# A change to a kernel

A Trainium2 kernel in raw Bass. Each change is traced through the code before it is run; then its result is given, and at the end why.

## The inputs

From the reference program:

~~~python
D_MODEL = 2048
BATCH = 1
SEQ = 256
DEPTH = 1
D_CONV = D_MODEL // 2
CONV_WIDTH = 3
N_HEADS = 16
N_KV_HEADS = 4
HEAD_DIM = 64
D_ATTN = N_HEADS * HEAD_DIM
D_KV = N_KV_HEADS * HEAD_DIM
WINDOW = 128
BLOCK = 128
ROPE_THETA = 10000.0
N_BRANCH = 2
D_FF = 5632
EPS = 1e-6
SPLIT_SIZES = (D_CONV, D_CONV, D_CONV, D_ATTN, D_KV, D_KV, D_MODEL, D_MODEL)
SPLIT_POINTS = tuple(int(p) for p in np.cumsum(SPLIT_SIZES)[:-1])
D_IN_PROJ = int(sum(SPLIT_SIZES))
D_MIX = D_MODEL
CONV_CH = D_MIX // 2
N_Q_HEADS = (D_MIX - CONV_CH) // HEAD_DIM
N_KV_HEADS_2 = 2
GQA_GROUP = N_Q_HEADS // N_KV_HEADS_2
ATTN_CH = N_Q_HEADS * HEAD_DIM
KV_CH = N_KV_HEADS_2 * HEAD_DIM
IN_COLS = 2 * CONV_CH + ATTN_CH + 2 * KV_CH
CONV_K = 31
ROT_DIM = HEAD_DIM // 4
ROPE_THETA_2 = 500000.0
N_KEYS = 128
N_EXPERTS = N_KEYS * N_KEYS
PEER_HEADS = 8
PEER_KEY_DIM = 256
PEER_HALF = PEER_KEY_DIM // 2
PEER_TOPK = 16
PEER_CHUNK = 128
_drawn_inputs = setup_inputs
def setup_inputs(seed=0):
    out = dict(first_inputs(seed))
    for name, value in second_inputs(seed + 1).items():
        if name != "x":
            out[name + "_2"] = value
    return out
def setup_inputs(seed=0):
    import zlib
    import numpy as np
    out = dict(_drawn_inputs(seed))
    spreads = {}
    factors = {'b_gate': 4.656,
     'sink_logits': 8.0,
     'norm1_g_2': 2.89,
     'conv_ln_g_2': 13.504,
     'conv_ln_b_2': 13.058,
     'q_norm_g_2': 7.602,
     'k_norm_g_2': 8.0,
     'attn_sinks_2': 164.902,
     'conv_dw_b_2': 6.001,
     'norm2_g_2': 5.788}
    for name, (base, spread) in spreads.items():
        noise = np.random.default_rng([zlib.crc32(name.encode()), seed]).standard_normal(out[name].shape)
        drawn = base * np.exp(spread * noise) if base else spread * noise
        out[name] = __import__('jax').numpy.asarray(drawn.astype(out[name].dtype))
    for name, factor in factors.items():
        out[name] = (out[name] * factor).astype(out[name].dtype)
    return out
~~~

## The kernel

This version passes the check below. Parts that the changes do not touch are left out, as marked.

~~~python
from contextlib import ExitStack
import numpy as np
import concourse.bass as bass
from concourse import mybir
F32 = mybir.dt.float32
F32R = mybir.dt.float32r
BF16 = mybir.dt.bfloat16
I32 = mybir.dt.int32
U32 = mybir.dt.uint32
ALU = mybir.AluOpType
ACT = mybir.ActivationFunctionType
AX = mybir.AxisListType
D = 2048
S = 256
EPS = 1e-6
NRAW = 5
NHI = 4
# ... lines 18 to 49 left out
class Engine:
# ... lines 51 to 63 left out
    def do(self, fn, *marks):
        self.wait(*marks)
        self.n += 1
        self.queue.append(lambda e: fn(e).then_inc(self.sem, 1))
        return (self.sem, self.n)
    def dma(self, fn, landing, *marks):
        self.wait(*marks)
        landing[1] += 16
        self.queue.append(lambda e: fn(e).then_inc(landing[0], 16))
        return (landing[0], landing[1])
# ... lines 74 to 80 left out
def _program(nc, a, out, ctx):
    def sem(name):
        return ctx.enter_context(nc.semaphore(name))
    PE, DV, AC, PO, SP = [Engine(sem("s_" + n)) for n in ("pe", "dve", "act", "pool", "sp")]
# ... lines 85 to 95 left out
    SINK = at("SINK", [128, 2, 16])
    QKG = at("QKG", [128, 2, 64])
    SM = at("SM", [128, 256])
# ... lines 99 to 101 left out
    UN = at("UN", [128, 2, D])
    gb_at = base[0]
    GB = at("GB", [128, D])
    RAW = at("RAW", [128, NRAW, 1024])
    HI = at("HI", [128, NHI, 1024], F32R)
    LO = at("LO", [128, NHI, 1024], F32R)
    XX = at("XX", [128, 16, 2, S], F32R)
    XH, XL = XX[:, :, 0, :], XX[:, :, 1, :]
    STAGE = at("STAGE", [128, 16, S], offset=base[0])
    FH = at("FH", [128, 16, S], F32R)
    UF = at("UF", [128, 16, S], offset=base[0])
    FL = at("FL", [128, 16, S], F32R)
# ... lines 114 to 116 left out
    K = 1024
    QT = over("QT", [128, 8, S], 0)
    KT = over("KT", [128, 4, S], 8 * K)
    V1 = over("V1", [128, 2, 256], 12 * K)
    GA = over("GA", [128, 16, S], 14 * K)
    GT = over("GT", [128, 4, S], 30 * K)
    AV = [over(f"AV{i}", [128, 4, S], 4 * K * i) for i in range(2)]
    GV = [over(f"GV{i}", [128, 4, S], 8 * K + 4 * K * i) for i in range(2)]
    GB1 = over("GB1", [128, D], 16 * K)
    JUNK = over("JUNK", [128, 2, 512], 34 * K)
    ZF = [over(f"ZF{i}", [128, 4, S], 24 * K + 4 * K * i) for i in range(2)]
    BF = over("BF", [128, 2, S], 32 * K)
    QT2 = QT
    KT2 = over("KT2", [128, 2, S], 8 * K)
    V2 = over("V2", [128, 2, 128], 10 * K)
    PT2 = over("PT2", [128, 2, 16, 128], 11 * K)
    Z2 = over("Z2", [128, 2, 1280], 11 * K)
    KD2 = over("KD2", [128, 2, 2, 128], 21 * K)
    HP = over("HP", [128, 8, 286], 27 * K)
    SG = over("SG", [128, 4, S], 36 * K)
    SUB = over("SUB", [128, 2, 16, 128], 0)
    KEYT = over("KEYT", [128, 16, 128], 16 * K)
    QH = [over(f"QH{i}", [128, 4, S], 24 * K + 4 * K * i) for i in range(2)]
    CAND = GB[:].rearrange("p (h i k) -> p h i k", i=16, k=16)
    CANE = over("CANE", [128, 2, 16, 16], 32 * K)
    assert arena + 40 * K <= 229344, arena
    TK = over("TK", [128, 3, 384], 34 * K)
    GM = [UN[:].rearrange("p t (k s) -> p (t k) s", s=S), over("GM1", [128, 16, S], 0)[:],
          over("GM2", [128, 16, S], 16 * K)[:]]
    HB = over("HB", [128, 4, S], 32 * K)
    GOH = over("GOH", [128, 2, 4, 3, 32, 2], 36 * K, BF16)
    EQ = over("EQ", [128, 2, 4, 32, 2], 39 * K, BF16)
    OH2 = at("OH2", [128, 2, 4, 128, 2], BF16, offset=gb_at)
    TG = at("TG", [128, 128, 3, 2], BF16, offset=gb_at + 4 * K)
    TR = at("TR", [128, 2, S], offset=gb_at + 6 * K)
    mask1_at = const_at + 4 * CONSTS["mask1"][0]
    BP = at("BP", [128, 2, S], offset=const_at + 4 * CONSTS["mask2"][0])
    TAB = at("TAB", [128, 2, S], BF16, offset=mask1_at)
    KEYS2 = at("KEYS2", [128, 128, 2], BF16, offset=mask1_at + K)
    PS = ctx.enter_context(nc.psum_tensor("PS", [128, 4096], F32))
    def bank(i):
        return PS[:, 512 * i:512 * i + 512]
    def const(name):
        o, n = CONSTS[name]
        return CONST[:, o:o + n]
    def par(name, i, n=1):
        o, _ = PARAMS[name]
        return PAR[:, o + i:o + i + n]
    ident = const("ident")
    def landing(name):
# ... lines 167 to 174 stand in the diff
    xin = a["x"].rearrange("(t p) d -> p t d", p=128)
    m_x = [SP.dma(lambda e, t=t: e.dma_start(RES[:, t, :], xin[:, t, :]), l_xt[t]) for t in range(2)]
    m_ident = SP.dma(lambda e: e.dma_start(CONST[:, 0:128], a["consts"][:, 0:128]), l_ident)
    m_gb = SP.dma(lambda e: e.dma_start(GB[:], rows(a["norms"][0])), l_gb)
    m_const = PO.dma(lambda e: e.dma_start(CONST[:, 128:N_CONST], a["consts"][:, 128:N_CONST]), l_const, m_gb)
    m_par = PO.dma(lambda e: e.dma_start(PAR[:], a["params"]), l_par, m_gb)
    for dst, src in ((SINK[:, 0, :], rows(a["sinks"][0])), (SINK[:, 1, :], rows(a["sinks"][1])),
                     (QKG[:, 0, :], rows(a["qkg"][0])), (QKG[:, 1, :], rows(a["qkg"][1])),
                     (POSI[:], a["pos"])):
        m_small = PO.dma(lambda e, dst=dst, src=src: e.dma_start(dst, src), l_small)
    units = []
    def add_units(name, groups, width=512):
        w = a[name]
        for g in groups:
            for u in range(w.shape[1]):
                units.append((w[g, u], w.shape[3]))
    add_units("w_in", [6, 7, 8, 2, 4, 0, 3, 5, 1, 9, 10, 11, 12])
    add_units("w_out_a", range(4))
    for g in range(4):
        add_units("w_in", [13 + g])
        add_units("w_o_attn", [g])
    add_units("w_mix_out", range(4))
    thirds = [range(0, 4), range(4, 8), range(8, 11)]
    for th in thirds:
        for q in th:
            add_units("ffn_w_up", [2 * q, 2 * q + 1, 22 + 2 * q, 23 + 2 * q])
# ... lines 201 to 209 stand in the diff
    add_units("peer_w_q", range(4))
    order = [("up", 0), ("up", 1), ("up", 2), ("down", 1), ("down", 0), ("down", 2)]
    order += [(d, c) for c in range(3, 8) for d in ("up", "down")]
    for way, c in order:
        if way == "up":
            if c < 3:
                add_units("peer_ut", range(4 * c, 4 * c + 4))
            else:
                add_units("peer_ut_rest", range(8 * (c - 3), 8 * (c - 3) + 8))
            continue
        for g in range(4):
            units.extend((a["peer_v"][g, 8 * c + u], 1024) for u in range(8))
    landed, hi_done, lo_done, mm_done = [], [], [], []
    def prepare(n):
        while len(hi_done) <= min(n, len(units) - 1):
            i = len(hi_done)
            while len(landed) <= min(i + NRAW - 1, len(units) - 1):
                j = len(landed)
                free = [hi_done[j - NRAW], lo_done[j - NRAW]] if j >= NRAW else None
                src, w = units[j]
                landed.append(SP.dma(lambda e, j=j, src=src, w=w: e.dma_start(RAW[:, j % NRAW, 0:w], src),
                                     l_raw[j % NRAW], free))
            w = units[i][1]
            raw, hi, lo = RAW[:, i % NRAW, 0:w], HI[:, i % NHI, 0:w], LO[:, i % NHI, 0:w]
            used = mm_done[i - NHI] if i >= NHI else None
            hi_done.append(AC.do(lambda e, raw=raw, hi=hi: e.activation(hi, raw, ACT.Copy), landed[i], used))
            lo_done.append(DV.do(lambda e, raw=raw, hi=hi, lo=lo: e.tensor_tensor(
                lo, raw, hi.bitcast(F32), ALU.subtract), hi_done[i], landed[i], used))
    background = []
    beside = []
    evacuations = []
    rate = [1]
    owed = [0]
    def advance(gens):
        while gens:
            try:
                next(gens[0])
                return
            except StopIteration:
                gens.pop(0)
    def step():
        advance(evacuations)
        advance(beside)
        owed[0] += rate[0]
        while owed[0] >= 1:
            owed[0] -= 1
            advance(background)
    def pause(n):
        for _ in range(n):
            yield
    def together(*gens):
        gens = list(gens)
        while gens:
            for g in gens[:]:
                try:
                    next(g)
                except StopIteration:
                    gens.remove(g)
            yield
    def settle():
        while evacuations:
            advance(evacuations)
    def flush():
        settle()
        while background or beside:
            advance(background)
            advance(beside)
    groups = [0]
    acc_free = [None, None]
    def product(by_token, nk, xh, xl, ready, k0=0, width=512):
        pair = groups[0] % 2
        groups[0] += 1
        banks = [bank(2 * pair), bank(2 * pair + 1)]
        for u in range(nk // 2):
            if u == 3:
                settle()
            i = len(mm_done)
            prepare(i + LOOK)
            hi = HI[:, i % NHI, 0:2 * width].rearrange("p (k n) -> p k n", k=2)
            lo = LO[:, i % NHI, 0:2 * width].rearrange("p (k n) -> p k n", k=2)
            first, last = u == 0, u == nk // 2 - 1
            def fn(e, u=u, hi=hi, lo=lo, first=first, last=last):
                if by_token:
                    for t in range(2):
                        o = banks[t][:, 0:width]
                        for k in range(2):
                            x, y = (z[:, k0 + 2 * u + k, 128 * t:128 * t + 128] for z in (xh, xl))
                            f, l = first and k == 0, last and k == 1
                            e.matmul(o, x, hi[:, k, :], start=f, stop=False, skip_group_check=True)
                            e.matmul(o, x, lo[:, k, :], start=False, stop=False, skip_group_check=True)
                            m = e.matmul(o, y, hi[:, k, :], start=False, stop=l, skip_group_check=True)
                    return m
                for c in range(width // 128):
                    o = banks[c // 2][:, 256 * (c % 2):256 * (c % 2) + 256]
                    for k in range(2):
                        x, y = (z[:, k0 + 2 * u + k, :] for z in (xh, xl))
                        h, w = (z[:, k, 128 * c:128 * c + 128] for z in (hi, lo))
                        f, l = first and k == 0 and c % 2 == 0, last and k == 1 and c % 2 == 1
                        e.matmul(o, h, x, start=f, stop=False, skip_group_check=True)
                        e.matmul(o, h, y, start=False, stop=False, skip_group_check=True)
                        m = e.matmul(o, w, x, start=False, stop=l, skip_group_check=True)
                return m
            mm_done.append(PE.do(fn, hi_done[i], lo_done[i], acc_free[pair] if first else None,
                                 ready(k0 + 2 * u + 1)))
            step()
        return pair, banks, mm_done[-1]
    sum_free = {}
    def product_both(ready, dst, rest, free):
        pair = groups[0] % 2
        groups[0] += 1
        halves = PS[:, 1024 * pair:1024 * pair + 1024].rearrange("p (c h s) -> p c h s", c=2, h=2)
        for u in range(4):
# ... lines 322 to 326 left out
            lo = LO[:, i % NHI, :].rearrange("p (k n) -> p k n", k=4)
            def fn(e, u=u, hi=hi, lo=lo):
                for c in range(2):
# ... lines 330 to 334 left out
                    for k in range(4):
                        m = e.matmul(o[:, 0:S], lo[:, k, w], XH[:, 4 * u + k, :], start=False, stop=u == 3 and k == 3,
                                     skip_group_check=True)
# ... lines 338 to 343 left out
        acc_free[pair] = sum_free[id(rest)] = m_sum = DV.do(lambda e: e.tensor_tensor(
            dst, halves[:, :, 0, :], rest[:], ALU.add), m, m_rest, free())
# ... lines 346 to 348 left out
    t_free = [None] * 4
    held = set()
    def spare():
        while t_next[0] % 4 in held:
            t_next[0] += 1
        i = t_next[0] % 4
        t_next[0] += 1
        return i, bank(4 + i), t_free[i]
    def rstd(ss, inv_n, v, y, m):
        m1 = DV.do(lambda e: e.tensor_scalar(v, ss, inv_n, EPS, ALU.mult, ALU.add), m)
        m2 = DV.do(lambda e: e.reciprocal(y, v), m1)
        m2 = AC.do(lambda e: e.activation(y, y, ACT.Sqrt), m2)
        m3 = DV.do(lambda e: e.tensor_tensor(ss, y, y, ALU.mult), m2)
        m4 = DV.do(lambda e: e.scalar_tensor_tensor(out=ss, in0=ss, scalar=-0.5, in1=v, op0=ALU.mult, op1=ALU.mult),
                   m3)
        return DV.do(lambda e: e.scalar_tensor_tensor(out=y, in0=ss, scalar=1.5, in1=y, op0=ALU.add, op1=ALU.mult),
                     m4)
# ... lines 366 to 375 left out
    def scale_of_both(m):
        ss, v, y1, y2, y = (SM[:, 232 + at:232 + at + n] for at, n in ((0, 4), (4, 2), (6, 2), (8, 2), (10, 2)))
        parts = SM[:, 0:32].rearrange("p (k x) -> p k x", k=2)[:, :, 0:8].rearrange("p k (t g) -> p k t g", t=2)
        m = DV.do(lambda e: e.tensor_reduce(ss.rearrange("p (k t) -> p k t", k=2), parts, AX.X, ALU.add), m)
        m1 = m = rstd(ss[:, 0:2], 1.0 / D, v, y1, m)
# ... lines 381 to 384 left out
    def scale_of(parts, m):
        ss, v, y = SM[:, 8:10], SM[:, 10:12], SM[:, 12:14]
# ... lines 387 to 395 left out
    def normed(scale_and_mark, gb, m_g, free, m_id=None):
# ... lines 397 to 423 left out
    def split(dh, dl, src, *m):
        mh = AC.do(lambda e: e.activation(dh, src, ACT.Copy), *m)
        ml = DV.do(lambda e: e.tensor_tensor(dl, src, dh.bitcast(F32), ALU.subtract), mh, *m)
        return [mh, ml]
# ... lines 428 to 551 left out
    x_ready, m_un, m_un_read = normed(scale_of(1, m_ssq[0]), GB, m_gb, None, m_ident)
    m_gb_read = m_un
    un = UN[:].rearrange("p t d -> p (t d)")
# ... lines 555 to 559 left out
    def rope(dst, src, t, nh, m):
# ... lines 561 to 563 left out
        before = m_rope[-1] if m_rope else None
        m1 = DV.do(lambda e: e.tensor_tensor(dst, src, c, ALU.mult), m, m_un_read, m_const)
        m2 = DV.do(lambda e: e.tensor_tensor(w[:, :, 0:32], src[:, :, 32:64],
                                             s[:, :, 0:32].to_broadcast([128, nh, 32]), ALU.mult), before)
        m3 = DV.do(lambda e: e.tensor_tensor(w[:, :, 32:64], src[:, :, 0:32],
# ... lines 569 to 571 left out
    for g in range(2):
        pair, banks, m = product(True, 16, XH, XL, x_ready)
        free = []
# ... lines 575 to 578 left out
        acc_free[pair] = free
    pair, banks, m = product(True, 16, XH, XL, x_ready)
    free = []
    for t in range(2):
        r, w = rope(k_tok[:, t, :, 0:64], banks[t][:, 0:256].rearrange("p (h d) -> p h d", d=64), t, 4, m)
        m_rope.append(DV.do(lambda e, t=t: e.tensor_copy(k_tok[:, t, :, 64:128], k_tok[:, t, :, 0:64]), w))
        free += [r, AC.do(lambda e, t=t, b=banks[t]: e.activation(V1[:, t, :], b[:, 256:512], ACT.Copy), m, r)]
    acc_free[pair] = free
# ... lines 587 to 591 left out
    CT = GB[:, 0:1024].rearrange("p (c s) -> p c s", c=4)
    PR = GB[:, 1024:2048].rearrange("p (c s) -> p c s", c=4)
    def taps(dst, src, w, c, m):
# ... lines 595 to 600 left out
    for half in range(2):
        pair, banks, m = product(False, 16, XH, XL, x_ready)
        acc_free[pair] = m_ct = [AC.do(lambda e, i=i, b=banks[i]: e.activation(CT[:, 2 * i:2 * i + 2, :], two(b),
                                                                              ACT.Copy), m, m_y) for i in range(2)]
        pair, banks, m = product(False, 16, XH, XL, x_ready)
        acc_free[pair] = m_pr = [DV.do(lambda e, i=i, b=banks[i]: e.tensor_tensor(
            PR[:, 2 * i:2 * i + 2, :], two(b), CT[:, 2 * i:2 * i + 2, :], ALU.mult), m, m_ct, m_y) for i in range(2)]
        m_cv = []
        for c in range(4):
            ct = 4 * half + c
            m1 = AC.do(lambda e, c=c, ct=ct: e.activation(CT[:, c, :], PR[:, c, :], ACT.Copy,
                                                          scale=par("cw1", 3 * ct + 1)), m_pr, m_par)
            m_cv.append(taps(CT[:, c, :], PR[:, c, :], "cw1", ct, m1))
        pair, banks, m = product(False, 16, XH, XL, x_ready)
        acc_free[pair] = m_b = [DV.do(lambda e, i=i, b=banks[i]: e.tensor_tensor(
            CT[:, 2 * i:2 * i + 2, :], two(b), CT[:, 2 * i:2 * i + 2, :], ALU.mult), m, m_cv) for i in range(2)]
# ... lines 617 to 619 left out
    m_gb = SP.dma(lambda e: e.dma_start(GB[:], rows(a["norms"][1])), l_gb, m_y)
    def gate(dst, g, banks, m, off, *more):
        return [AC.do(lambda e, c=c: e.activation(dst[:, c, :], two(banks[c // 2])[:, c % 2, :], ACT.Sigmoid,
                                                  bias=par("bg", off + 4 * g + c)), m, m_par, *more)
                for c in range(4)]
    m_ga = []
    for g in range(4):
        pair, banks, m = product(False, 16, XH, XL, x_ready)
        acc_free[pair] = gate(GA[:, 4 * g:4 * g + 4, :], g, banks, m, 0)
        m_ga.append(acc_free[pair])
    m_ya = []
    for g in range(4):
        pair, banks, m = product(False, 8, FH, FL, lambda k: y_conv[(k - 8) // 4], k0=8)
        acc_free[pair] = [DV.do(lambda e, i=i, b=banks[i], d=GA[:, 4 * g + 2 * i:4 * g + 2 * i + 2, :]:
                                e.tensor_tensor(d, two(b), d, ALU.mult), m, m_ga[g]) for i in range(2)]
        m_ya.append(acc_free[pair])
# ... lines 636 to 638 left out
    for g in range(4):
        pair, banks, m = product(False, 16, XH, XL, x_ready)
        m_g = gate(GT[:], g, banks, m, 16, m_gt)
        acc_free[pair] = m_g
        if g == 3:
            m_x_read = m
        if g == 0:
            flush()
            m_x = SP.dma(lambda e: e.dma_start(RES[:], xin), l_x, box1["sc_free"])
        pair, banks, m = product(False, 8, FH, FL, lambda k: [box1[0], box1[1]])
        m_1 = [DV.do(lambda e, i=i, b=banks[i]: e.tensor_tensor(GT[:, 2 * i:2 * i + 2, :], two(b),
                                                                GT[:, 2 * i:2 * i + 2, :], ALU.mult), m, m_g)
               for i in range(2)]
        acc_free[pair] = m_1
        d = GA[:, 4 * g:4 * g + 4, :]
        m_gt = DV.do(lambda e, d=d: e.tensor_tensor(d, d, GT[:], ALU.add), m_1, m_ya[g])
        m_yb.append(m_gt)
        if g == 3:
            for j in range(4):
                mix_ready[j] = split(XH[:, 4 * j:4 * j + 4, :], XL[:, 4 * j:4 * j + 4, :],
                                     GA[:, 4 * j:4 * j + 4, :], m_x_read, m_yb[j])
    m_y_read = mm_done[-1]
    un_free = [box1["pt_read"]]
    def residual(banks, m, g, last, *more):
# ... lines 663 to 665 left out
        for t in range(2):
            d = RES[:, t, 512 * g:512 * g + 512]
            r = DV.do(lambda e, d=d, b=banks[t]: e.tensor_tensor(d, b, d, ALU.add), m, *more)
            marks.append(r)
            if last:
                squares(d, t, g, UN[:, t, 512 * g:512 * g + 512], r, un_free)
        return marks
    m_junk = [None, None]
    def residual_both(banks, m, g, *more):
        c = slice(512 * g, 512 * g + 512)
# ... lines 676 to 680 left out
        for t in range(2):
            r = DV.do(lambda e, t=t: e.tensor_tensor(UN[:, t, c], RES[:, t, c], GB[:, c], ALU.mult), marks[t], m_gb,
                      un_free)
            squares(UN[:, t, c], t, g, UN[:, t, c], r, into=SSG)
        return marks
    for g in range(4):
        pair, banks, m = product(True, 16, XH, XL, lambda k: mix_ready[k // 4])
        acc_free[pair] = residual(banks, m, g, True, m_x)
    m_x_read = mm_done[-1]
    x_ready, m_un, m_un_read = normed(scale_of(4, m_ssq[0]), GB, m_gb, m_x_read)
    m_gb = SP.dma(lambda e: e.dma_start(GB[:], rows(a["norms"][2])), l_gb, m_un)
    un_free.append(m_un_read)
    m_gb1 = SP.dma(lambda e: e.dma_start(GB1[:], rows(a["norms"][3])), l_gb1, mix_ready)
    def centred(dst, z, c0, ms, free, marks, then):
        for b in range(2):
            srcs = [(c, z[:, c, :]) for c in (2 * b, 2 * b + 1)]
            m = ms[b]
            for c, src in srcs:
                m1 = AC.do(lambda e, c=c, src=src: e.activation(dst[:, c, :], src, ACT.Identity,
                                                                bias=par("fb", c0 + c),
                                                                scale=par("fw", 3 * (c0 + c) + 1)), m, free)
            marks += [taps(dst[:, c, :], src, "fw", c0 + c, m1) for c, src in srcs]
            yield
# ... lines 704 to 707 left out
    m_down = m_y_read
    n_ff = 0
    for n, th in enumerate(thirds):
        act_ready = []
        for q in th:
            av, gv = AV[n_ff % 2], GV[n_ff % 2]
            silu = []
            def first(m, av=av, silu=silu):
                silu.append(AC.do(lambda e: e.activation(av[:], av[:], ACT.Silu), m))
            def second(m, av=av, gv=gv, silu=silu, j=4 * (q - th[0]), i=n_ff % 2, act_ready=act_ready, m_down=m_down):
                m = DV.do(lambda e: e.tensor_tensor(gv[:], gv[:], av[:], ALU.mult), m, silu[0])
                ff_free[i] = split(FH[:, j:j + 4, :], FL[:, j:j + 4, :], gv[:], m, m_down)
                act_ready.append(ff_free[i])
            for i, (dst, c0, then) in enumerate(((av, 4 * q, first), (gv, 44 + 4 * q, second))):
                z, marks = ZF[i], []
                ms = [product_both(x_ready, z[:, 2 * b:2 * b + 2, :], BF, lambda i=i: zf_free[i]) for b in range(2)]
                zf_free[i] = marks
                evacuations.append(centred(dst, z, c0, ms, ff_free[n_ff % 2], marks, then))
            n_ff += 1
        for g in range(4):
            pair, banks, m = product(True, 4 * len(th), FH, FL, lambda k: act_ready[k // 4])
            if n == 2:
                acc_free[pair] = residual_both(banks, m, g, m_un)
            else:
                acc_free[pair] = residual(banks, m, g, False, m_un)
        if n == 0:
            m_gb1 = DV.do(lambda e: e.tensor_tensor(GB1[:], GB1[:], GB[:], ALU.mult), m_gb, m_gb1)
        m_down = mm_done[-1]
    m_x_read = m_down
    y1, m_y1, both = scale_of_both(m_ssq[0])
    x_ready, m_un, m_un_read = normed(both, GB1, m_gb1, m_x_read)
# ... lines 739 to 745 stand in the diff
    C2 = float(np.float32(TWO_PI - C1))
    C3 = float(np.float32(TWO_PI - C1 - C2))
    MAGIC = 12582912.0
    m = DV.do(lambda e: e.tensor_copy(SM[:, 14:16], POSI[:]), m_small)
    for t in range(2):
        m = DV.do(lambda e, t=t: e.tensor_scalar(rot[0][:, t, :], const("invf"), SM[:, 14 + t:15 + t], None,
                                                 ALU.mult), m, m_const)
    m = DV.do(lambda e: e.tensor_scalar(rot[1], rot[0], 1.0 / TWO_PI, None, ALU.mult), m)
    m = DV.do(lambda e: e.tensor_scalar(rot[1], rot[1], MAGIC, None, ALU.add), m)
    m = DV.do(lambda e: e.tensor_scalar(rot[1], rot[1], MAGIC, None, ALU.subtract), m)
    for c in (C1, C2, C3):
        m = DV.do(lambda e, c=c: e.scalar_tensor_tensor(out=rot[0], in0=rot[1], scalar=-c, in1=rot[0],
                                                        op0=ALU.mult, op1=ALU.add), m)
    m = DV.do(lambda e: e.tensor_scalar(rot[2], rot[0], float(np.pi / 2), None, ALU.add), m)
    m = DV.do(lambda e: e.tensor_scalar(rot[3], rot[2], float(np.pi), None, ALU.is_gt), m)
    m = DV.do(lambda e: e.scalar_tensor_tensor(out=rot[2], in0=rot[3], scalar=-TWO_PI, in1=rot[2],
                                               op0=ALU.mult, op1=ALU.add), m)
    PI_ = 3.1415925
    m1 = DV.do(lambda e: e.tensor_scalar(rot[0], rot[0], PI_, -PI_, ALU.min, ALU.max), m)
    m2 = DV.do(lambda e: e.tensor_scalar(rot[2], rot[2], PI_, -PI_, ALU.min, ALU.max), m)
# ... lines 766 to 831 stand in the diff
    def causal_pe(c, m_h):
        i, b, fr = spare()
        held.add(i)
        def build(ks):
            made = []
            for k in ks:
                n = diagonals[0] % 16
                diagonals[0] += 1
                made.append((k, n, AC.do(lambda e, k=k, n=n: e.activation(
                    DG[:, n, :], ident, ACT.Copy, scale=par("cw2", 31 * c + k)), dg_read[n])))
            return made
        made = build(range(0, 4))
        for k0 in range(4, 35, 4):
            yield
            now, made = made, build(range(k0, min(k0 + 4, 31)))
            for k, n, m in now:
                dg_read[n] = m = PE.do(lambda e, k=k, n=n: e.matmul(
# ... lines 849 to 920 stand in the diff
    x_ready, m_un, m_un_read = normed(scale_of(4, m_ssq[0]), GB, m_gb, m_x_read)
    NEG = -3.0e38
    chosen = [None, None]
    def best(v, idx, s, m):
        m = DV.do(lambda e: e.max(v[:, 0:8], s), m)
        ma = DV.do(lambda e: e.max_index(idx[:, 0:8], v[:, 0:8], s), m)
        m = DV.do(lambda e: e.match_replace(s, v[:, 0:8], s, NEG), m, ma)
        m = DV.do(lambda e: e.max(v[:, 8:16], s), m)
        return DV.do(lambda e: e.max_index(idx[:, 8:16], v[:, 8:16], s), m, ma)
    last_choice = [None]
    def choose(t, g):
        T = TK[:, t, :]
        dd = T[:, 32 * g:32 * g + 32].rearrange("p (h k) -> p h k", k=16)
        halves = [T[:, 128 * p + 32 * g:128 * p + 32 * g + 32] for p in (1, 2)]
        W = TK[:, 2, :]
        v16, i16, f16 = W[:, 0:64], W[:, 64:128].bitcast(U32), W[:, 128:192]
        vals, cidx, sel = W[:, 192:224], W[:, 224:256].bitcast(U32), W[:, 256:288].bitcast(U32)
        self_, sm = W[:, 288:320], W[:, 352:354]
        f4 = f16.rearrange("p (h s k) -> p h s k", s=2, k=16)
        before = last_choice[0]
        m_i = []
        for i in range(4):
            m_i.append(best(v16[:, 16 * i:16 * i + 16], i16[:, 16 * i:16 * i + 16], SUB[:, t, 4 * g + i, :],
                            [m_sub[t][g], before, m_un]))
            yield
        m = DV.do(lambda e: e.tensor_copy(f16, i16), m_i)
        sh = [128, 16, 16]
        ms = []
        for h in range(2):
            cand = CAND[:, h]
            m_c = DV.do(lambda e, h=h, cand=cand: e.tensor_tensor(
                cand, v16[:, 32 * h:32 * h + 16].unsqueeze(2).to_broadcast(sh),
                v16[:, 32 * h + 16:32 * h + 32].unsqueeze(1).to_broadcast(sh), ALU.add), m_i)
            ms.append(best(vals[:, 16 * h:16 * h + 16], cidx[:, 16 * h:16 * h + 16],
                           cand.rearrange("p i k -> p (i k)"), m_c))
            yield
        v2 = vals.rearrange("p (h k) -> p h k", k=16)
        m1 = DV.do(lambda e: e.tensor_tensor(dd, v2, v2[:, :, 0:1].to_broadcast([128, 2, 16]), ALU.subtract), ms)
        m_dd = m1
        for p, (op, n) in enumerate(((ALU.logical_shift_right, 4), (ALU.bitwise_and, 15))):
            m1 = DV.do(lambda e, op=op, n=n: e.tensor_scalar(sel, cidx, n, None, op), ms, m1)
            m1 = DV.do(lambda e: e.tensor_copy(self_, sel), m1)
            w = self_.unsqueeze(2).to_broadcast([128, 32, 16])
            io = const("iota")[:, 0:16].unsqueeze(1).to_broadcast([128, 32, 16])
            c3 = CANE[:].rearrange("p h k m -> p (h k) m")
            m1 = DV.do(lambda e, w=w, io=io, c3=c3: e.tensor_tensor(c3, io, w, ALU.is_equal), m1)
            m1 = DV.do(lambda e, p=p: e.tensor_tensor(CANE[:], CANE[:], f4[:, :, p, :].unsqueeze(2).to_broadcast(
                [128, 2, 16, 16]), ALU.mult), m1, m)
            m1 = DV.do(lambda e, p=p, c3=c3: e.tensor_reduce(halves[p], c3, AX.X, ALU.add), m1)
            yield
            if p == 0:
                m_e = AC.do(lambda e: e.activation(dd, dd, ACT.Exp), m_dd)
        m_x2 = m1
        m1 = DV.do(lambda e: e.tensor_reduce(sm, dd, AX.X, ALU.add), m_e)
        m1 = DV.do(lambda e: e.reciprocal(sm, sm), m1)
        m_gate = DV.do(lambda e: e.tensor_tensor(dd, dd, sm.unsqueeze(2).to_broadcast([128, 2, 16]), ALU.mult), m1)
# ... lines 977 to 981 left out
    rate[0] = 0.9
    for g in range(4):
        pair, banks, m = product(False, 16, XH, XL, x_ready)
        qh = QH[g % 2]
        acc_free[pair] = m_qh = [AC.do(lambda e, i=i, qh=qh, b=banks[i]: e.activation(
            qh[:, 2 * i:2 * i + 2, :], two(b), ACT.Copy), m, qh_free[g % 2], box2["pt_read"], conv_ready)
            for i in range(2)]
        for t in range(2):
            i, b, fr = spare()
            def fn(e, g=g, t=t, b=b, qh=qh):
                for j in range(4):
                    m = e.matmul(b[:, 128 * j:128 * j + 128], qh[:, j, 128 * t:128 * t + 128], KEYT[:, 4 * g + j, :],
                                 start=True, stop=True, skip_group_check=True)
                return m
            m = PE.do(fn, fr, m_qh, m_keys)
            qh_free[g % 2] = m
            d = SUB[:, t, 4 * g:4 * g + 4, :]
            t_free[i] = AC.do(lambda e, b=b, d=d: e.activation(d, b.rearrange("p (k s) -> p k s", k=4), ACT.Copy), m,
                              conv_ready, box2["pt_read"], box2[1])
            m_sub[t].append(t_free[i])
        if g < 3:
            background.extend(choose(t, g) for t in range(2))
    m_keys_read = m
    background.extend(choose(t, 3) for t in range(2))
    m_tab = []
    def tables():
        turned = []
        for t in range(2):
            i, b, fr = spare()
            def fn(e, t=t, b=b):
                for j in range(3):
                    m = e.transpose(b[:, 128 * j:128 * j + 128], TK[:, t, 128 * j:128 * j + 128], ident)
                return m
            turned.append((i, b, PE.do(fn, fr, chosen)))
        read = [m for _, _, m in turned]
        m_tab.append(DV.do(lambda e: e.tensor_copy(KEYS2[:], const("iota").unsqueeze(2).to_broadcast([128, 128, 2])),
# ... lines 1018 to 1020 left out
        for t, (i, b, _) in enumerate(turned):
            c = slice(128 * t, 128 * t + 128)
            tg = [TG[:, 64 * t:64 * t + 64, n, :] for n in range(3)]
            m1 = DV.do(lambda e, b=b, c=c: e.tensor_copy(TAB[:, 0:2, c], b[:, 128:384].rearrange(
                "p (i s) -> p i s", i=2)), read)
            r1, r2 = two_each(TR[:, 0, c]), two_each(TR[:, 1, c])
            m2 = DV.do(lambda e, b=b, tg=tg: e.tensor_copy(tg[0], two_each(b[:, 0:128])), read)
            m3 = DV.do(lambda e, b=b, tg=tg, r1=r1: e.tensor_tensor(r1, two_each(b[:, 0:128]), tg[0], ALU.subtract),
                       m2)
            m4 = DV.do(lambda e, tg=tg, r1=r1: e.tensor_copy(tg[1], r1), m3)
# ... lines 1031 to 1040 left out
    def gates(r, spread):
# ... lines 1042 to 1058 left out
        for blk in range(32):
# ... lines 1060 to 1064 left out
            if k == 0:
                i, b, fr = spare()
# ... lines 1067 to 1074 left out
            if k:
                src = b.rearrange("p (t k) -> p k t", k=32)
# ... lines 1077 to 1092 left out
    def hidden(c, j, ms, free, act_ready):
        nonlocal hb_free
        m1 = [gelu(HB[:, 2 * i:2 * i + 2, :], ms[i]) for i in range(2)]
# ... lines 1096 to 1098 left out
    def up(c, free, act_ready):
        for j in range(4):
            ms = [product_both(x_ready, HB[:, 2 * i:2 * i + 2, :], BP, lambda: hb_free) for i in range(2)]
# ... lines 1102 to 1124 left out
        rate[0] = 1.15
# ... lines 1126 to 1155 left out
    rate[0] = 1
    down(1, ready[1], split_into(ready[0], GM[2], m_first))
    gm_read[2].extend(ready[0])
    rate[0] = 1.4
# ... lines 1160 to 1162 left out
    rate[0] = 1
# ... lines 1164 to 1168 left out
        free = down(c, ready[c])
    SP.wait(free)
# ... lines 1171 to 1187 left out
def _units(w, width=512, tiles=2):
# ... lines 1189 to 1239 left out
~~~

## The check

Each version is built for the chip and then run in the instruction-level simulator with its race detector on. The run must end, and the outputs must be finite and agree with the reference within bounds. A version can fail by a data race, a semaphore race, a deadlock, NaN or inf, wrong values, a read of memory that it has not written, or a refusal by the build. The simulator fills memory that was never written with NaN and refuses most reads of bytes that still belong to an earlier tile.

## Change 1, to the kernel above

~~~diff
--- before.py
+++ after.py
@@ -167,8 +167,8 @@
         return [sem(name), 0]
     l_x = landing("l_x")
     l_xt = [landing(f"l_x{t}") for t in range(2)]
-    l_ident, l_const, l_par, l_small, l_gb, l_gb1, l_keys, l_out = [landing("l_" + n) for n in (
-        "ident", "const", "par", "small", "gb", "gb1", "keys", "out")]
+    l_ident, l_const, l_par, l_small, l_gb, l_gb1, l_bi, l_gb2, l_keys, l_out = [landing("l_" + n) for n in (
+        "ident", "const", "par", "small", "gb", "gb1", "bi", "gb2", "keys", "out")]
     l_raw = [landing(f"l_raw{i}") for i in range(NRAW)]
     def rows(v, n=128):
         return v.partition_broadcast(n)
@@ -201,9 +201,10 @@
         for g in range(4):
             for u in range(2 * th[0], 2 * th[-1] + 2):
                 units.append((a["ffn_w_down"][g, u], 1024))
+    add_units("w_in_2c", [2, 0])
     add_units("w_in_2q", [0, 1])
     add_units("w_in_2kv", [0], 256)
-    add_units("w_in_2c", [2, 0, 3, 1])
+    add_units("w_in_2c", [3, 1])
     for u0 in (4, 0):
         for g in range(4):
             units.extend((a["w_out_2"][g, u0 + u], 1024) for u in range(4))
@@ -739,7 +740,8 @@
     for q in range(4):
         for t in range(2):
             m_res = scaled(RES, y1, GB, q, t, m_y1, m_gb)
-    m_bi = SP.dma(lambda e: e.dma_start(GB[:, 0:1280], rows(a["b_qkv_2"])), l_gb, m_res)
+    BI = UF[:].rearrange("p c s -> p (c s)")[:, 0:1280]
+    m_bi = PO.dma(lambda e: e.dma_start(BI, rows(a["b_qkv_2"])), l_bi, m_down)
     rot = [ROT[:, i, :].rearrange("p (t f) -> p t f", t=2) for i in range(12)]
     TWO_PI = 2.0 * np.pi
     C1 = 6.28125
@@ -766,66 +768,24 @@
     m_sin = AC.do(lambda e: e.activation(rot[4], rot[0], ACT.Sin), m1)
     m_cos = AC.do(lambda e: e.activation(rot[5], rot[2], ACT.Sin), m2)
     sin2, cos2 = rot[4], rot[5]
-    z_done = [[], []]
     arena_free = [m_un, ff_free]
-    for g in range(3):
-        w = 512 if g < 2 else 256
-        pair, banks, m = product(True, 16, XH, XL, x_ready, width=w)
-        free = []
-        for t in range(2):
-            d = Z2[:, t, 512 * g:512 * g + w]
-            r = DV.do(lambda e, d=d, g=g, w=w, b=banks[t]: e.tensor_tensor(
-                d, b[:, 0:w], GB[:, 512 * g:512 * g + w], ALU.add), m, m_bi, arena_free)
-            free.append(r)
-            z_done[t].append(r)
-        acc_free[pair] = free
-    m_bi_read = free
-    m_qk = []
-    for t in range(2):
-        z = Z2[:, t, 0:1152].rearrange("p (h d) -> p h d", d=64)
-        sq = un[:, 2048 * t:2048 * t + 1152]
-        ss, v, y = (SM[:, 112 + 20 * (3 * t + i):112 + 20 * (3 * t + i) + 18] for i in range(3))
-        m = AC.do(lambda e, t=t, sq=sq: e.activation(sq, Z2[:, t, 0:1152], ACT.Square), z_done[t], m_un_read)
-        m = DV.do(lambda e, sq=sq, ss=ss: e.tensor_reduce(ss, sq.rearrange("p (h d) -> p h d", d=64), AX.X, ALU.add),
-                  m)
-        m = rstd(ss, 1.0 / 64, v, y, m)
-        m = DV.do(lambda e, z=z, y=y: e.tensor_tensor(z, z, y.unsqueeze(2).to_broadcast([128, 18, 64]), ALU.mult), m)
-        m = [DV.do(lambda e, z=z, i=i, lo=lo, n=n: e.tensor_tensor(
-            z[:, lo:lo + n, :], z[:, lo:lo + n, :], QKG[:, i, :].unsqueeze(1).to_broadcast([128, n, 64]), ALU.mult),
-            m, m_small) for i, lo, n in ((0, 0, 16), (1, 16, 2))]
-        r1, r2 = z[:, :, 0:8], z[:, :, 8:16]
-        c, s = (w[:, t, :].unsqueeze(1).to_broadcast([128, 18, 8]) for w in (cos2, sin2))
-        w4 = [un[:, 2048 * t + 1200 + 144 * i:2048 * t + 1344 + 144 * i].rearrange("p (h d) -> p h d", d=8)
-              for i in range(4)]
-        ms = [DV.do(lambda e, o=o, r=r, f=f: e.tensor_tensor(o, r, f, ALU.mult), m, m_sin, m_cos)
-              for o, r, f in ((w4[0], r1, c), (w4[1], r2, s), (w4[2], r2, c), (w4[3], r1, s))]
-        m1 = DV.do(lambda e, r1=r1, w4=w4: e.tensor_tensor(r1, w4[0], w4[1], ALU.subtract), ms)
-        m2 = DV.do(lambda e, r2=r2, w4=w4: e.tensor_tensor(r2, w4[2], w4[3], ALU.add), ms)
-        kz = Z2[:, t, 1024:1152].rearrange("p (k d) -> p k d", k=2)
-        m3 = [DV.do(lambda e, t=t, j=j, kz=kz: e.tensor_copy(KD2[:, t, :, 64 * j:64 * j + 64], kz), m1, m2)
-              for j in range(2)]
-        m4 = AC.do(lambda e, t=t: e.activation(V2[:, t, :], Z2[:, t, 1152:1280], ACT.Copy), z_done[t])
-        m_qk += [m1, m2, m3, m4]
-    box2 = {"sc_free": m_qk, "dst_free": m_down}
-    sc2 = UN[:].rearrange("p t (h k) -> p (t h) k", k=256)
-    background.append(pause(12))
-    background.append(attention(2, Z2[:, :, 0:1024], KD2, V2, QT2, KT2, sc2, PT2, const("mask2"), SINK[:, 1, :], 8,
-                                m_qk, box2, False))
-    rate[0] = 2
     CV = GB[:].rearrange("p (c s) -> p c s", c=8)
     m_pad = DV.do(lambda e: e.memset(HP[:, :, 0:30], 0.0), arena_free)
     m_cv = [None] * 8
-    def causal(cs, m_h):
+    def causal(cs, m_h, taps):
+        n = 0
         for c in cs:
             m_cv[c] = DV.do(lambda e, c=c: e.tensor_scalar(CV[:, c, :], HP[:, c, 0:S], par("cw2", 31 * c),
-                                                           par("cb2", c), ALU.mult, ALU.add), m_h, m_pad, m_bi_read)
+                                                           par("cb2", c), ALU.mult, ALU.add), m_h, m_pad, m_res)
+        yield
         for k in range(1, 31):
             for c in cs:
                 m_cv[c] = DV.do(lambda e, c=c, k=k: e.scalar_tensor_tensor(
                     out=CV[:, c, :], in0=HP[:, c, k:k + S], scalar=par("cw2", 31 * c + k), in1=CV[:, c, :],
                     op0=ALU.mult, op1=ALU.add), m_cv[c])
-            if k % 2 == 0:
-                yield
+                n += 1
+                if n % taps == 0:
+                    yield
     DG = STAGE[:].rearrange("p c s -> p (c s)")[:, 0:2048].rearrange("p (i j) -> p i j", j=128)
     dg_read = [m_down] * 16
     diagonals = [0]
@@ -849,72 +809,141 @@
                     b[:, 0:S], DG[:, n, :], HP[:, c, k:k + S], start=k == 0, stop=k == 30, skip_group_check=True),
                     m, m_h, m_pad, fr if k == 0 else None)
         m_cv[c] = t_free[i] = DV.do(lambda e: e.tensor_scalar(CV[:, c, :], b[:, 0:S], par("cb2", c), None, ALU.add),
-                                    m, m_bi_read)
+                                    m, m_res)
         held.discard(i)
-    m_h = None
-    for half in range(2):
+    def conv_input(half, m_h):
         pair, banks, m = product(False, 16, XH, XL, x_ready)
-        acc_free[pair] = m_sg = [AC.do(lambda e, c=c, half=half, banks=banks: e.activation(
+        acc_free[pair] = m_sg = [AC.do(lambda e, c=c: e.activation(
             SG[:, c, :], two(banks[c // 2])[:, c % 2, :], ACT.Sigmoid, bias=par("b2", 8 + 4 * half + c)), m, m_h,
             arena_free) for c in range(4)]
         pair, banks, m = product(False, 16, XH, XL, x_ready)
-        m_h = [DV.do(lambda e, c=c, half=half, banks=banks: e.scalar_tensor_tensor(
+        acc_free[pair] = m_h = [DV.do(lambda e, c=c: e.scalar_tensor_tensor(
             out=HP[:, 4 * half + c, 30:286], in0=two(banks[c // 2])[:, c % 2, :], scalar=par("b2", 4 * half + c),
             in1=SG[:, c, :], op0=ALU.add, op1=ALU.mult), m, m_sg) for c in range(4)]
-        acc_free[pair] = m_h
-        if half == 0:
-            beside.append(causal([0, 1, 2, 3], m_h))
-        else:
-            on_pe = [together(causal_pe(4, m_h), causal_pe(5, m_h)), together(causal_pe(6, m_h), causal_pe(7, m_h))]
+        return m_h
+    m_h = conv_input(0, None)
+    beside.append(causal([0, 1, 2, 3], m_h, 3))
+    z_done = [[], []]
+    for g in range(3):
+        w = 512 if g < 2 else 256
+        pair, banks, m = product(True, 16, XH, XL, x_ready, width=w)
+        free = []
+        for t in range(2):
+            d = Z2[:, t, 512 * g:512 * g + w]
+            r = DV.do(lambda e, d=d, g=g, w=w, b=banks[t]: e.tensor_tensor(
+                d, b[:, 0:w], BI[:, 512 * g:512 * g + w], ALU.add), m, m_bi, arena_free)
+            free.append(r)
+            z_done[t].append(r)
+        acc_free[pair] = free
+    m_bi_read = free
+    m_qk = []
+    def heads_normed(t):
+        z = Z2[:, t, 0:1152].rearrange("p (h d) -> p h d", d=64)
+        sq = un[:, 2048 * t:2048 * t + 1152]
+        ss, v, y = (SM[:, 112 + 20 * (3 * t + i):112 + 20 * (3 * t + i) + 18] for i in range(3))
+        m = AC.do(lambda e: e.activation(sq, Z2[:, t, 0:1152], ACT.Square), z_done[t], m_un_read)
+        m_qk.append(AC.do(lambda e: e.activation(V2[:, t, :], Z2[:, t, 1152:1280], ACT.Copy), z_done[t]))
+        yield
+        m = DV.do(lambda e: e.tensor_reduce(ss, sq.rearrange("p (h d) -> p h d", d=64), AX.X, ALU.add), m)
+        yield
+        m = rstd(ss, 1.0 / 64, v, y, m)
+        yield
+        m = DV.do(lambda e: e.tensor_tensor(z, z, y.unsqueeze(2).to_broadcast([128, 18, 64]), ALU.mult), m)
+        yield
+        m = [DV.do(lambda e, i=i, lo=lo, n=n: e.tensor_tensor(
+            z[:, lo:lo + n, :], z[:, lo:lo + n, :], QKG[:, i, :].unsqueeze(1).to_broadcast([128, n, 64]), ALU.mult),
+            m, m_small) for i, lo, n in ((0, 0, 16), (1, 16, 2))]
+        yield
+        r1, r2 = z[:, :, 0:8], z[:, :, 8:16]
+        c, s = (w[:, t, :].unsqueeze(1).to_broadcast([128, 18, 8]) for w in (cos2, sin2))
+        w4 = [un[:, 2048 * t + 1200 + 144 * i:2048 * t + 1344 + 144 * i].rearrange("p (h d) -> p h d", d=8)
+              for i in range(4)]
+        ms = [DV.do(lambda e, o=o, r=r, f=f: e.tensor_tensor(o, r, f, ALU.mult), m, m_sin, m_cos)
+              for o, r, f in ((w4[0], r1, c), (w4[1], r2, s), (w4[2], r2, c), (w4[3], r1, s))]
+        yield
+        m1 = DV.do(lambda e: e.tensor_tensor(r1, w4[0], w4[1], ALU.subtract), ms)
+        m2 = DV.do(lambda e: e.tensor_tensor(r2, w4[2], w4[3], ALU.add), ms)
+        kz = Z2[:, t, 1024:1152].rearrange("p (k d) -> p k d", k=2)
+        m3 = [DV.do(lambda e, j=j: e.tensor_copy(KD2[:, t, :, 64 * j:64 * j + 64], kz), m1, m2) for j in range(2)]
+        m_qk.extend([m1, m2, m3])
+        yield
+    box2 = {"sc_free": m_qk, "dst_free": m_down}
+    sc2 = UN[:].rearrange("p t (h k) -> p (t h) k", k=256)
+    background.append(together(heads_normed(0), heads_normed(1)))
+    background.append(attention(2, Z2[:, :, 0:1024], KD2, V2, QT2, KT2, sc2, PT2, const("mask2"), SINK[:, 1, :], 8,
+                                m_qk, box2, False))
+    m_h = conv_input(1, m_h)
     m_x_read = mm_done[-1]
+    beside.append(causal([4], m_h, 3))
+    on_pe = [causal_pe(c, m_h) for c in (5, 6, 7)]
+    rate[0] = 2
     while on_pe or 1 not in box2:
         step()
         advance(on_pe)
+    while beside:
+        advance(beside)
     box1["pt_read"] = box2["sc_free"]
     un_free.append(box2["sc_free"])
     rate[0] = 1
+    conv_ready = []
+    def layer_normed():
+        nonlocal m_gb, m_keys
+        i, b, fr = spare()
+        held.add(i)
+        mu = b[:, 0:S]
+        HV = HP[:].rearrange("p c s -> p (c s)")[:, 0:2048].rearrange("p (c s) -> p c s", c=8)
+        def summed(o, src, c, m):
+            return PE.do(lambda e: e.matmul(o, const("mean"), src[:, c, :], start=c == 0, stop=c == 7,
+                                            skip_group_check=True), m)
+        for c in range(8):
+            m = summed(mu, CV, c, [fr, m_cv[c]])
+            if c == 3:
+                yield
+        yield
+        i2, b, fr = spare()
+        held.add(i2)
+        var = b[:, 0:S]
+        quarters, m_sq = [], []
+        for q in range(4):
+            c2 = slice(2 * q, 2 * q + 2)
+            quarters.append(DV.do(lambda e, c2=c2: e.tensor_tensor(
+                CV[:, c2, :], CV[:, c2, :], mu.unsqueeze(1).to_broadcast([128, 2, S]), ALU.subtract), m))
+            m_sq.append(AC.do(lambda e, c2=c2: e.activation(HV[:, c2, :], CV[:, c2, :], ACT.Square), quarters[q],
+                              m_cv))
+            if q % 2:
+                yield
+        t_free[i] = quarters
+        held.discard(i)
+        for q in range(4):
+            for c in (2 * q, 2 * q + 1):
+                m = summed(var, HV, c, [fr, m_sq[q]])
+            if q == 1:
+                yield
+        yield
+        vv, yy = SG[:, 0, :], SG[:, 1, :]
+        t_free[i2] = m = DV.do(lambda e: e.tensor_copy(SG[:, 2, :], var), m)
+        held.discard(i2)
+        m_yy = rstd(SG[:, 2, :], 1.0, vv, yy, m)
+        yield
+        for half in range(2):
+            c4 = slice(4 * half, 4 * half + 4)
+            m = DV.do(lambda e, c4=c4: e.tensor_tensor(CV[:, c4, :], CV[:, c4, :], yy.unsqueeze(1).to_broadcast(
+                [128, 4, S]), ALU.mult), m_yy)
+            ms = [AC.do(lambda e, c=c: e.activation(HV[:, c, :], CV[:, c, :], ACT.Silu, bias=par("lnb", c),
+                                                    scale=par("lng", c)), m)
+                  for c in range(4 * half, 4 * half + 4)]
+            yield
+            conv_ready.append(split(FH[:, 4 * half:4 * half + 4, :], FL[:, 4 * half:4 * half + 4, :],
+                                    HV[:, 4 * half:4 * half + 4, :], ms, m_down, dg_read, m_bi_read))
+            yield
+        m_gb = PO.dma(lambda e: e.dma_start(GB[:], rows(a["norms"][4])), l_gb2, ms)
+        m_keys = PO.dma(lambda e: e.dma_start(KEYT[:], a["keys"]), l_keys, box2["pt_read"], ms)
+    m_keys = None
+    background.append(layer_normed())
     for g in range(4):
         pair, banks, m = product(True, 8, FH, FL, lambda k: [box2[0], box2[1]], k0=8)
         acc_free[pair] = residual(banks, m, g, False, m_res)
     flush()
-    i, b, fr = spare()
-    mu = b[:, 0:S]
-    HV = HP[:].rearrange("p c s -> p (c s)")[:, 0:2048].rearrange("p (c s) -> p c s", c=8)
-    def summed(o, src, c, m):
-        return PE.do(lambda e: e.matmul(o, const("mean"), src[:, c, :], start=c == 0, stop=c == 7,
-                                        skip_group_check=True), m)
-    for c in range(8):
-        m = summed(mu, CV, c, [fr, m_cv[c]])
-    i2, b, fr = spare()
-    var = b[:, 0:S]
-    quarters = []
-    for q in range(4):
-        c2 = slice(2 * q, 2 * q + 2)
-        quarters.append(DV.do(lambda e, c2=c2: e.tensor_tensor(
-            CV[:, c2, :], CV[:, c2, :], mu.unsqueeze(1).to_broadcast([128, 2, S]), ALU.subtract), m))
-    t_free[i] = quarters
-    for q in range(4):
-        c2 = slice(2 * q, 2 * q + 2)
-        m_sq = AC.do(lambda e, c2=c2: e.activation(HV[:, c2, :], CV[:, c2, :], ACT.Square), quarters[q])
-        for c in (2 * q, 2 * q + 1):
-            m = summed(var, HV, c, [fr, m_sq])
-    i = i2
-    vv, yy = SG[:, 0, :], SG[:, 1, :]
-    m = DV.do(lambda e: e.tensor_copy(SG[:, 2, :], var), m)
-    t_free[i] = m
-    m = rstd(SG[:, 2, :], 1.0, vv, yy, m)
-    m_yy = m
-    conv_ready = []
-    for half in range(2):
-        c4 = slice(4 * half, 4 * half + 4)
-        m = DV.do(lambda e, c4=c4: e.tensor_tensor(CV[:, c4, :], CV[:, c4, :], yy.unsqueeze(1).to_broadcast(
-            [128, 4, S]), ALU.mult), m_yy)
-        ms = [AC.do(lambda e, c=c: e.activation(HV[:, c, :], CV[:, c, :], ACT.Silu, bias=par("lnb", c),
-                                                scale=par("lng", c)), m) for c in range(4 * half, 4 * half + 4)]
-        conv_ready.append(split(FH[:, 4 * half:4 * half + 4, :], FL[:, 4 * half:4 * half + 4, :],
-                                HV[:, 4 * half:4 * half + 4, :], ms, m_down))
-    m_gb = SP.dma(lambda e: e.dma_start(GB[:], rows(a["norms"][4])), l_gb, ms)
-    m_keys = SP.dma(lambda e: e.dma_start(KEYT[:], a["keys"]), l_keys, box2["pt_read"], ms)
     for g in range(4):
         pair, banks, m = product(True, 8, FH, FL, lambda k: conv_ready[k // 4])
         acc_free[pair] = residual(banks, m, g, True, m_res)
~~~

### Trace

1. Hunks in order.
 - `landing`: adds `l_bi` and `l_gb2`, two new DMA semaphores.
 - Units: `w_in_2c [2, 0]` moves ahead of `2q` and `2kv`; `[3, 1]` stays behind.
 - Bias: lands in `BI`, a view of `UF` (1280 fp32), through `PO`, after `m_down`. Before, it landed in `GB` after `m_res`.
 - The q/k/v products and head norm move below the first conv half and become generators. `causal` gains `taps`, and `m_bi_read` becomes `m_res`.
 - The gated conv input becomes `conv_input(half, m_h)` over `SG`, `HP` and four accumulator banks. Channel 4 moves from PE to DVE.
 - The layer norm becomes the generator `layer_normed`, using two held spare banks. The `GB` and `KEYT` loads move to `PO`.

2. Unit order against product order. `conv_input(0, None)` runs two products of 8 units each (groups 2, 0), then three by-token products use `2q` 0, `2q` 1 and `2kv` at width 256, then `conv_input(1, m_h)` uses 3 and 1. The list reads `[2, 0]`, `[0, 1]`, `[0]`, `[3, 1]`. Each product consumes the weights meant for it.

3. Does `BI` overwrite live bytes? `UF` is declared at `base[0]` just before `FL`, so `BI` covers `FL` chunks 0 to 4. The FFN-down matmuls that read `FL` end at `m_down`, and the DMA waits for that. The next writer seen is the `split` into `FL[:, 0:4]` and `FL[:, 4:8]`, which now carries `m_bi_read`. Attention's result is read with `k0=8`, chunks 8 to 15. Whether left-out lines use `UF` under its own name cannot be seen. The printed lines close this.

4. `DG` sits on `STAGE`, first 2048 floats, that is `FH` chunks 0 to 7. The same `split` now waits `dg_read`, evaluated when `layer_normed` runs, after the `on_pe` loop has emptied. Closed by that operand.

5. `CV` is `GB`. Its first writer, `tensor_scalar` on `CV[:, c, :]`, waits `m_res`, the mark the old bias DMA used before overwriting the same `GB`. `HP` padding waits `arena_free`, whose `ff_free` covers the last FFN evacuations over `ZF`. HP spans arena bytes 27K to about 35.9K. PT2 starts at 11K and is 16 KiB long, so it ends at 27K: no overlap.

6. Head norm as a generator. `background` advances its first entry until it stops, so `together(heads_normed(0), heads_normed(1))` finishes before attention gets its first step, and `m_qk` is full by then if attention is lazy, as its use in `background` implies. Scalars for t=0 occupy SM 112 to 169, for t=1 172 to 229, short of 232. Names `z`, `sq`, `ss`, `v`, `y`, `kz`, `r1`, `r2` are each bound once per generator, which matters for the next step.

7. Callbacks run late: `self.queue.append(lambda e: fn(e).then_inc(self.sem, 1))` only stores `fn`. Any free name in `fn` takes the value it has when the queue is emitted. Does any moved lambda lose a default argument whose name is rebound afterwards?
 - `layer_normed` rebinds `b`, but its lambdas use `mu` and `var`, bound once each.
 - `heads_normed` rebinds only `m`, unused inside lambdas.
 - `conv_input` binds `pair, banks, m = product(...)` twice. The old sigmoid lambda was `lambda e, c=c, half=half, banks=banks:`. The new one is `lambda e, c=c:` with `two(banks[c // 2])` in its body.
 So the sigmoid's `banks` resolves to the function's final binding, the second product's banks.

8. Concrete numbers. `pair = groups[0] % 2` and `groups[0] += 1` make consecutive products alternate. Say the first product takes pair 0, banks 0 and 1, and the second pair 1, banks 2 and 3. When emitted, the four sigmoids for c = 0..3 read banks 2, 2, 3, 3, but their wait is still `m` of the first product. The intended gate values in banks 0 and 1 are never read. If the parity is the other way, the roles swap and nothing else changes. Half 1 repeats it.

9. Is there an edge that happens to order these reads with PE's writes into that pair? The second product's first matmul waits `hi_done[i]`, `lo_done[i]`, `acc_free[pair]` and `x_ready`. `acc_free` of that pair names earlier readers, not `m_sg`; `m_sg` is stored for the other pair. `prepare(i + LOOK)` with a positive look-ahead has already queued the first unit's high-part copy on AC before the sigmoids, so `hi_done` does not imply that the sigmoids ran. `LOOK` is on a left-out line; four HI slots and the call's shape point to a positive value. PE therefore begins writing the second pair with `start=f` as soon as the first product ends, while ACT reads the same bank and partitions. Later units' high copies lie behind the sigmoids on AC, but that does not help the first units. The DVE reader `m_h` waits both `m` and `m_sg`, which orders only its own read.

10. The Trainium skill's PSUM page says a TensorE write and a ScalarE read of one bank × quadrant at once is a collision with wrong data and no arbitration. So this is a PSUM conflict as well as a missing dependency. Were `LOOK` zero, the reads would be ordered ahead of the writes, and the sigmoids would take stale contents of the other pair: finite wrong gates.

11. Remaining places. `GB` reload on `PO` under `l_gb2` waits `ms`, the last Silu marks on ACT, behind which lie the earlier ones and the DVE scaling they depend on. `KEYT` waits `box2["pt_read"]` and `ms`. `nonlocal m_gb, m_keys` is met by outer bindings, and `flush()` runs the generator before `conv_ready` is needed. Held spares: layer norm holds two of four after `causal_pe` has released its own. `while beside: advance(beside)` completes `m_cv[4]` before the layer norm is queued.

12. Forecast. The one fault found is the late-bound `banks` in `conv_input`: the sigmoid reads PSUM that the next product is writing, and nothing orders the two for its first units. The race detector should meet this at half 0, ahead of any comparison of outputs. Wrong values stand behind it as the second possibility.

Verdict before the run: it fails with a data race (chance of passing: 4 in 100).

### Result

The version failed with a data race.

~~~text
PsumBankConflict: PSUM bank conflict (core 0): Activation READ(PS) and the earlier PE WRITE(PS) both use PSUM bank 0, partitions 0-31, and nothing orders them: the earlier instruction is PE instruction #8452 and engine Activation is only synchronized with PE instructions through #8440.
Prior Instruction I-24762 :  PE Matmult out=[dt.float32@PS_set+256:[[4096, 128], [1, 256]]] in=[dt.float32r@XX_62_set+512:[[8192, 128], [1, 256]], dt.float32r@LO_61_set+640:[[4096, 128], [1, 128]]] start_tensor_calc=False stop_tensor_calc=False tile_size=(128, 128) tile_position=(0, 0) 
Current Instruction I-5390 : ACT Activation wait:S[s_pe]>=538 out=[dt.float32@SG_87_set:[[1024, 128], [1, 256]]] in=[dt.float32@PS_set:[[4096, 128], [1, 256]], dt.float32@PAR_50_set+416:[[696, 128], [1, 1]], 1, 0] func=ActivationFunctionType.Sigmoid  update:S[s_act]++1
~~~

## Trying a fix

Steps 7 to 9 found this fault. PE #8452, writing PS+256 from LO_61+640, is the twelfth matmul of the second product's first unit; the sigmoid's wait of 538 covers only #8440. Bank 0 belongs to that second product, the reverse of step 8's parity. The sigmoid needs its own `banks`.

~~~diff
--- before.py
+++ after.py
@@ -814,5 +814,5 @@
     def conv_input(half, m_h):
         pair, banks, m = product(False, 16, XH, XL, x_ready)
-        acc_free[pair] = m_sg = [AC.do(lambda e, c=c: e.activation(
+        acc_free[pair] = m_sg = [AC.do(lambda e, c=c, banks=banks: e.activation(
             SG[:, c, :], two(banks[c // 2])[:, c % 2, :], ACT.Sigmoid, bias=par("b2", 8 + 4 * half + c)), m, m_h,
             arena_free) for c in range(4)]
~~~

The default argument fixes `banks` when the sigmoid is queued, so its reads match its wait and `acc_free[pair]` guards the right banks. The `m_h` lambda needs nothing, since the last binding is its own. No space, count or wait changes. The remaining risk is a fault this stop hid: the biases in `UF`, the layer norm's held banks or a left-out user of the same bytes. The printed waits cover these, so a pass is likely. Chance of passing: 84 in 100.

The patched version passed the check.

The run confirms that freezing `banks` on the sigmoid cures the fault; the patched version was not run on a chip. The patch adds no wait and gives up nothing of the change: the first sigmoids still may run beside the second product, now on the other pair. The `scalar_tensor_tensor` lambda still takes `banks` late, rightly so, because no binding follows it. No other printed place needs the same mend.

## Why change 1 failed

The deciding rule is Python's late binding, seen in the code: a stored lambda takes a free name's value when it runs, while its wait is fixed when it is queued. The original loop's `banks=banks` protected the sigmoid. A chip is harmed too: the Trainium skill's PSUM page gives wrong read data and an error for such a collision, and without an overlap the gates would still come from the wrong banks.

The trace in hindsight. The forecast of a data race was right. Step 7 decided it, by asking which free names are rebound before the stored lambda runs; step 9 found no edge from the sigmoids to the second product's first unit.

One phrase of step 1 is false: the q/k/v products stay a plain loop, and only the head norm becomes a generator. No later step rests on it.

Step 8 left the parity open. The printed calls make 85 products before `conv_input(0, None)`, so its first product takes pair 1 and the sigmoids read banks 0, 0, 1, 1. Half 1 starts after 90 products and would read banks 2 and 3, so the reported bank places the failure in half 0, as step 12 said.

Step 9 rested on a guess that the left-out `LOOK` is positive; the reported overlap in the first unit supports it. Steps 3 and 6 leaned on left-out uses of `UF` and on `attention` being lazy; the patched version's pass found no fault there.

To carry over. When loop code is moved into a function whose lambdas run later, check every free name in each lambda for a later rebinding, in that function or in a scope around it, above all a PSUM handle reused for two products, and compare the default arguments with those of the old lambda.
